# A change to a kernel

A Trainium2 kernel in Tile. Each change is traced through the code before it is run; then its result is given, and at the end why.

## The inputs

From the reference program:

~~~python
D_MODEL = 1024
BATCH = 1
SEQ = 512
DEPTH = 1
GRID_W = 64
MEM_LEN = 256
N_BRANCHES = 3
RET_HEADS = 4
RET_QK_DIM = 128
RET_V_DIM = 256
RET_CHUNK = 128
ROPE_BASE = 10000.0
NA_HEADS = 8
NA_HEAD_DIM = 64
NA_ROWS = 8
NA_COLS = 16
XA_HEADS = 4
XA_HEAD_DIM = 128
MOE_GROUPS = 4
MOE_EXPERTS_PER_GROUP = 4
MOE_TOP_K = 2
MOE_D_FF = 512
RMS_EPS = 1e-6
GN_EPS = 1e-5
RET_QK_WIDTH = RET_HEADS * RET_QK_DIM
RET_V_WIDTH = RET_HEADS * RET_V_DIM
NA_WIDTH = NA_HEADS * NA_HEAD_DIM
XA_WIDTH = XA_HEADS * XA_HEAD_DIM
IN_SPLITS = (RET_QK_WIDTH, RET_QK_WIDTH, RET_V_WIDTH, RET_V_WIDTH, NA_WIDTH, NA_WIDTH, NA_WIDTH, XA_WIDTH, N_BRANCHES * D_MODEL)
IN_WIDTH = 2 * RET_QK_WIDTH + 2 * RET_V_WIDTH + 3 * NA_WIDTH + XA_WIDTH + N_BRANCHES * D_MODEL
DEPTH_2 = 2
CTX_LEN = 256
ROPE_THETA = 10000.0
EPS = 1e-6
Q_BLOCK = 128
MLA_HEADS = 4
MLA_Q_RANK = 256
MLA_KV_RANK = 128
MLA_NOPE = 64
MLA_ROPE = 32
MLA_V = 64
DIFF_HEADS = 4
DIFF_QK = 32
DIFF_V = 2 * DIFF_QK
GQA_HEADS = 8
def setup_inputs(seed=0):
    out = dict(first_inputs(seed))
    for name, value in second_inputs(seed + 1).items():
        if name != "x":
            out[name + "_2"] = value
    return out
def setup_inputs(seed=0):
    import zlib
    import numpy as np
    out = dict(_drawn_inputs(seed))
    spreads = {}
    factors = {'ret_norm_gain': 14.223,
     'na_rpb': 12.648,
     'g_mem': 8.0,
     'b_router_group': 26.715,
     'b_router_expert': 22.706,
     'g_final': 2.79,
     'g_attn_pre_2': 3.048,
     'g_mla_q_2': 8.0,
     'g_mla_kv_2': 6.485,
     'lambda_q2_2': 4.429,
     'lambda_k2_2': 7.562,
     'g_diff_sub_2': 24.024,
     'g_gqa_q_2': 8.0,
     'g_gqa_k_2': 8.0,
     'g_ffn_post_2': 2.897,
     'g_ffn': 5.349,
     'g_attn_post_2': 4.95,
     'lambda_q1_2': 8.0,
     'lambda_k1_2': 8.0}
    for name, (base, spread) in spreads.items():
        noise = np.random.default_rng([zlib.crc32(name.encode()), seed]).standard_normal(out[name].shape)
        drawn = base * np.exp(spread * noise) if base else spread * noise
        out[name] = jnp.asarray(drawn.astype(out[name].dtype))
    for name, factor in factors.items():
        out[name] = (out[name] * factor).astype(out[name].dtype)
    return out
~~~

## The kernel

This version passes the check below. Parts that the changes do not touch are left out, as marked.

~~~python
import math
from contextlib import ExitStack, contextmanager
import numpy as np
import concourse.bass as bass
import concourse.tile as tile
from concourse import mybir
F = mybir.dt.float32
R = mybir.dt.float32r
I32 = mybir.dt.int32
AF = mybir.ActivationFunctionType
OP = mybir.AluOpType
AX = mybir.AxisListType
PSUM = bass.MemoryType.PSUM
# ... lines 14 to 28 left out
class Kern:
# ... lines 30 to 37 left out
    def pool(self, name, bufs=1, space=None):
        if space is None:
            return self.tc.tile_pool(name=name, bufs=bufs)
        return self.tc.tile_pool(name=name, bufs=bufs, space=space)
# ... lines 42 to 47 left out
        for name, at, k in chunks:
# ... lines 49 to 51 left out
    def raw(self, ap, n=2048):
        raw = self.wp.tile([128, 2048], F, name="raw", tag="raw", bufs=self.NRAW)
        self.nc.sync.dma_start(raw[:, :n], ap)
        return raw
    def pair(self, raw, n=2048, k=None, steps=1, pin=False, eng=None):
        nc = self.nc
        keep = self.tc.keep_in_program_order if pin else lambda x: x
        hi = self.wp.tile([128, 2048], R, name="whi", tag="whi", bufs=self.NW)
        lo = self.wp.tile([128, 2048], R, name="wlo", bufs=self.NW)
# ... lines 61 to 67 left out
    def split(self, hi, lo, src, scale=None, bias=None):
        nc = self.nc
        if scale is None:
            nc.scalar.activation(hi, src, AF.Copy)
            nc.vector.tensor_tensor(lo, src, hi.bitcast(F), op=OP.subtract)
        else:
            nc.scalar.activation(hi, src, AF.Copy, scale=scale)
            nc.vector.scalar_tensor_tensor(lo, src, scale, hi.bitcast(F), op0=OP.mult, op1=OP.subtract)
# ... lines 76 to 81 left out
    def psum(self, mm, big=0, words=1024, own=()):
        self._n = getattr(self, "_n", 0) + 1
        with self.pool("psum%d" % self._n, 1, PSUM) as p:
            self.ps, self.nmm, self.nbig, self.wbig, self.own = p, mm, big, words, dict(own)
            yield
    def mm(self, name="mm"):
        if name in self.own:
            return self.ps.tile([128, 512], F, name=name, tag=name, bufs=self.own[name])
        return self.ps.tile([128, 512], F, name=name, tag="mm", bufs=self.nmm)
# ... lines 91 to 95 left out
        return self.yp.tile([128, 6, 1024], dtype, name=name, tag="rows", bufs=1)
    def tr(self, out, in_):
        k = in_.shape[0]
        if in_.dtype == R:
            self.nc.tensor.transpose(out.bitcast(R), in_, self.identr[:k, :k])
        else:
            self.nc.tensor.transpose(out, in_, self.ident[:k, :k])
# ... lines 103 to 105 left out
    def bcast_rows(self, ap, n, parts=128):
# ... lines 107 to 130 left out
        self.ident = c.tile([128, 128], F, name="ident")
# ... lines 132 to 134 left out
        self.identr = c.tile([128, 128], R, name="identr")
# ... lines 136 to 147 left out
        self.NRAW, self.NW = 3, 3
        self.cp = es.enter_context(self.pool("consts"))
        self.wp = es.enter_context(self.pool("weights"))
# ... lines 151 to 193 left out
        row = self.s8("g_mix", [2048], F)
# ... lines 195 to 197 left out
        for _ in range(5):
# ... lines 199 to 208 left out
        raw, hi, lo = (self.wp.tile([128, 2048], d, name="first" + nm, tag=nm, bufs=b) for nm, d, b in
                       (("raw", F, self.NRAW), ("whi", R, self.NW), ("wlo", R, self.NW)))
# ... lines 211 to 249 left out
    def proj_b(self, g, evac, after=lambda t: None, before=()):
# ... lines 251 to 274 left out
    def retention(self):
# ... lines 276 to 284 left out
        def queries(c):
            for nm, g in (("q", 0), ("k", 2)):
                T = qk[nm, c] = self.s8(nm + "T", [2, 2, 512])
# ... lines 288 to 299 left out
                def turned(t, T=T, rows=rows):
                    pt = self.mm("rpt")[:, :256]
                    for h in range(2):
                        self.tr(pt[:, h * 128:(h + 1) * 128], rows[t][:, h, :])
                    ts = slice(t * 128, t * 128 + 128)
                    self.split(T[:, 0, :, ts], T[:, 1, :, ts], pt.rearrange("p (h t) -> p h t", h=2))
# ... lines 306 to 313 left out
        def scores(hd):
            E = self.ph.tile([128, 896], F, name="decay")
            nc.vector.tensor_scalar(E, diff, lg[:, hd:hd + 1], None, op0=OP.mult)
            nc.vector.scalar_tensor_tensor(E, diff, lg[:, 4 + hd:5 + hd], E, op0=OP.mult, op1=OP.min)
            nc.scalar.activation(E, E, AF.Exp)
            pps[hd] = [self.s8("rp", [2, 2, 512]) for _ in range(2)]
            q, k, h = qk["q", hd // 2], qk["k", hd // 2], hd % 2
            for j in range(4):
                js = slice(j * 128, j * 128 + 128)
                p = self.mm("rs")
                self.mm3(p, k[:, 0, h, js], k[:, 1, h, js], q[:, 0, h], q[:, 1, h], True, True)
                pf = self.t5("pf")
                nc.vector.scalar_tensor_tensor(pf, p, scale, E[:, (3 - j) * 128:(3 - j) * 128 + 512], op0=OP.mult, op1=OP.mult)
                pp = pps[hd][j // 2]
                self.split(pp[:, 0, j % 2], pp[:, 1, j % 2], pf)
# ... lines 329 to 358 left out
        q2 = sm.tile([128, 8], F, name="dec_q2")
        nc.vector.tensor_tensor(q2, q, q, op=OP.mult)
# ... lines 361 to 404 left out
        self.yp = self.es.enter_context(self.tc.tile_pool(name="rows", bufs=1, side="right"))
# ... lines 406 to 410 left out
    def branch_out(self, yT, nk, wname, gate_group, first=False, middle=lambda: None):
# ... lines 412 to 449 left out
    def neighbourhood(self):
# ... lines 451 to 454 left out
        T = {}
        for nm, gr in (("q", 12), ("k", 14)):
# ... lines 457 to 469 left out
        bias = {}
        def scores(i):
            hd, j = divmod(i, 2)
            if j == 0:
                bias[hd] = bt = self.ph.tile([128, 3, 256], F, name="nabias", bufs=2)
                nc.gpsimd.dma_start(bt.rearrange("p y n -> p (y n)"), ed.rearrange("a (r h) n -> h (a r) n", h=8)[hd])
                nc.vector.scalar_tensor_tensor(bt, bt, 8.0, mask, op0=OP.mult, op1=OP.add)
            f, ro = hd // 2, (hd % 2) * 64
            rs = slice(ro, ro + 64)
            p = self.mm("ns")
            sc = self.t5("nsc", F, (2, 256))
            m = self.small.tile([128, 2], F, name="smx")
            for a in range(2):
                b = 3 - 2 * j - a
                qs = slice(b * 128, b * 128 + 128)
                ks = slice(starts[3 - b], starts[3 - b] + 256)
                pa = p[:, a * 256:a * 256 + 256]
                self.mm3(pa, T["q"][0][rs, f, qs], T["q"][1][rs, f, qs], T["k"][0][rs, f, ks], T["k"][1][rs, f, ks], True, True)
                nc.vector.tensor_tensor_reduce(sc[:, a], pa, bias[hd][:, j + a], 0.125, -3.0e38, op0=OP.add, op1=OP.max,
                                               accum_out=m[:, a:a + 1])
            return sc, self.exps(sc, sc, m, 1.0)
# ... lines 491 to 504 left out
        rows = self.memory_rows()
        oT = self.rows_to_T(o[:, ::-1])
        self.branch_out(oT, 4, "w_na_o", 24, middle=lambda: self.memory_keys(rows))
    def exps(self, out, s, m, scale):
        nc = self.nc
        nm = self.small.tile([128, 2], F, name="snm")
        nc.vector.tensor_scalar(nm, m, -scale, None, op0=OP.mult)
        su = self.small.tile([128, 2], F, name="ssu")
        for a in range(2):
            nc.scalar.activation(out[:, a], s[:, a], AF.Exp, bias=nm[:, a:a + 1], scale=scale, accum_out=su[:, a:a + 1])
        rec = self.small.tile([128, 2], F, name="srec")
        nc.vector.reciprocal(rec, su)
        return rec
    def pairs(self, n, scores, values, *chunks):
        nc = self.nc
        probs = {i: scores(i) for i in range(2)}
        turned = {}
        for i in range(n + 1):
            if i + 2 < n:
                probs[i + 2] = scores(i + 2)
            if i < n:
                pr, rec = probs.pop(i)
# ... lines 527 to 541 left out
    def rows_to_T(self, o):
        oT = [[self.s8("oTh", [4, 512])], [self.s8("oTl", [4, 512])]]
# ... lines 544 to 551 left out
        rows = []
# ... lines 553 to 588 left out
    def memory_attention(self):
# ... lines 590 to 596 left out
        def scores(i):
            hd, j = divmod(i, 2)
            p = self.mm("xs")
            pv = p.rearrange("p (a k) -> p a k", a=2)
            for a in range(2):
                qs = slice((2 * j + a) * 128, (2 * j + a) * 128 + 128)
                self.mm3(pv[:, a], xh[:, hd, qs], xl[:, hd, qs], mk[:, 0, hd], mk[:, 1, hd], True, True)
            m = self.small.tile([128, 2], F, name="smx")
            nc.vector.tensor_reduce(m, pv, axis=AX.X, op=OP.max)
            pr = self.t5("xpr", F, (2, 256))
            return pr, self.exps(pr, pv, m, 128.0 ** -0.5)
# ... lines 608 to 619 left out
        oT = self.rows_to_T(o)
# ... lines 621 to 656 left out
    def moe(self):
# ... lines 658 to 677 left out
        L = ph.tile([128, 4, 20], F, name="rL")
# ... lines 679 to 686 left out
        def turned(t):
            if t >= 2:
                self.context_products(t - 2)
            for c in range(2):
                p = self.mm("trp")
                for k in range(4):
                    self.tr(p[:, k * 128:k * 128 + 128], hr[t][:, 0, (4 * c + k) * 128:(4 * c + k) * 128 + 128])
                o = hr[t][:, 1, 512 * c:512 * c + 512]
                if c == 0:
                    nc.scalar.activation(o, p, AF.Copy)
                else:
                    nc.vector.tensor_copy(o, p)
# ... lines 699 to 729 left out
        nc.vector.tensor_reduce(gw, dg, axis=AX.X, op=OP.add)
        nc.vector.reciprocal(gw, gw)
        el = L[:, :, 4:20].rearrange("p t (g e) -> p t g e", g=4)
        ogb = og[:, :, :, None].to_broadcast([128, 4, 4, 4])
        ex = T("rex", 4, 4, 4)
        nc.vector.tensor_tensor(ex, el, ogb, op=OP.mult)
# ... lines 736 to 740 left out
        m2, o2 = onehot(ig2, "r2")
# ... lines 742 to 750 left out
        A = T("rA", 3, 4, 16)
# ... lines 752 to 763 left out
        pc = self.mm("rcnt")
        nc.tensor.matmul(pc[:, :16], ltri[:, 128:256], C[:, 4], start=True, stop=True)
        self.context_products(4)
        rk = T("rrk", 4, 16)
# ... lines 768 to 827 left out
        for _ in range(4):
            self.fetch(self.s8("rawx", [2048], F))
        for _ in range(self.NRAW):
# ... lines 831 to 836 left out
        bufs = (ph.tile([128, 1], I32, name="pix"), *places(), self.s8("praw", [2048], F),
                [self.mm("pmm0"), self.mm("pmm1")])
# ... lines 839 to 905 left out
        def turned(t):
            if t == 0:
                hT.extend([self.s8("hTx", [4, 512]) for _ in range(2)] for _ in range(2))
            o = g2[t][:, 1]
            nc.vector.tensor_scalar(o, xr[t], r4[:, t:t + 1], None, op0=OP.mult)
            self.modulated(0, "a", t, o, hT, t * 128)
# ... lines 912 to 919 left out
    def gathered_T(self, xg):
        n = self.CAP
        xt = self.s8("xt", [2, 8, n])
        for c in range(2):
# ... lines 924 to 926 left out
            pv = p.rearrange("p (k s) -> p k s", k=4)
            self.split(xt[:, 0, 4 * c:4 * c + 4], xt[:, 1, 4 * c:4 * c + 4], pv)
        return xt
    def fetch(self, place=None, queue=None):
        nm = next(self.order, None)
# ... lines 932 to 934 left out
        if place is None:
            raw = self.raw(ap)
        else:
            raw = place
            (queue or self.nc.sync).dma_start(raw, ap)
        self.raws.append((raw, nm[3], place))
    def next_weight(self):
        raw, k, place = self.raws.pop(0)
# ... lines 943 to 946 left out
    def experts(self, idx, y_d, ahead, y15, middle, before_last):
# ... lines 948 to 979 left out
        def rows(e):
            if e < 16:
                nc.gpsimd.indirect_dma_start(out=xy[e % 2][:, 0], out_offset=None, in_=self.h_rows,
                                             in_offset=bass.IndirectOffsetOnAxis(ap=idx[:n, e:e + 1], axis=0))
        rows(0)
        for _ in range(2):
# ... lines 986 to 989 left out
        for e in range(16):
# ... lines 991 to 999 left out
            hd = [self.t5("hidT", R, (4, n)) for _ in range(2)]
            turn(hd, 0, g0)
            if prev is not None:
# ... lines 1003 to 1012 left out
        ahead.extend([self.next_weight() for _ in range(2)])
        self.first_w = {7: self.W(self.i["w_in2"][0, 7], k=8, pin=True)}
        down(*prev[:2], None)
    def expert_plain(self, e, j, bufs):
        nc = self.nc
        ix, xg, xt, hd, y, raw, ps = bufs
        nc.sync.dma_start(ix, self.idx_d[j][bass.ds(e, 1)].rearrange("a p -> p a"))
        nc.gpsimd.indirect_dma_start(out=xg, out_offset=None, in_=self.h_rows,
                                     in_offset=bass.IndirectOffsetOnAxis(ap=ix[:, :1], axis=0))
        for c in range(2):
            for k in range(4):
                self.tr(ps[0][:, k * 128:k * 128 + 128], xg[:, (4 * c + k) * 128:(4 * c + k + 1) * 128])
            nc.scalar.activation(xt[:, 4 * c:4 * c + 4], ps[0].rearrange("p (k s) -> p k s", k=4), AF.Copy)
        def load(name, c, k):
            nc.sync.dma_start(raw, self.i[name][bass.ds(e, 1), c].rearrange("a p n -> p (a n)"))
            return raw.rearrange("p (k n) -> p k n", k=k)
        for c in range(2):
            for i, nm in enumerate(("e_gate", "e_up")):
                w = load(nm, c, 8)
# ... lines 1032 to 1036 left out
            for k in range(2):
                self.tr(ps[0][:, k * 128:k * 128 + 128], g[:, k * 128:k * 128 + 128])
            nc.scalar.activation(hd[:, 2 * c:2 * c + 2], ps[0][:, :256].rearrange("p (k s) -> p k s", k=2), AF.Copy)
        for c in range(2):
            w = load("e_down", c, 4)
            for kt in range(4):
                nc.tensor.matmul(ps[0], hd[:, kt], w[:, kt], start=kt == 0, stop=kt == 3)
            nc.scalar.activation(y[:, c * 512:c * 512 + 512], ps[0], AF.Copy)
        nc.sync.dma_start(self.yo_d[bass.ds(e * 4 + j, 1)].rearrange("a p d -> p (a d)"), y)
    PQ, PK, PV, DQ, DK, DV, GQ, GK, GV, PN = 0, 384, 768, 1024, 1280, 1536, 1792, 2304, 2432, 2560
    def second_block(self):
        nc, tc = self.nc, self.tc
        self.c_d = tc.dram_tile([2, 128, 1024], F, name="c_d")
        with self.pool("b2c") as cp, self.pool("small2", 4) as self.small:
            self.bp = cp
# ... lines 1052 to 1058 stand in the diff
                        nc.sync.dma_start(self.o["dbg"][t * 128:(t + 1) * 128], yB[:, t])
                    return
                with self.pool("l_h") as hp, self.psum(6, own=dict(trp=2)):
                    hT = self.h_pair(hp)
                    self.attn_out(l, yB, hT, hp, nq)
                    self.ffn(l, hT, hp, nq)
                    if l == 0 and self.stop not in ("ao0", "fo0"):
                        with self.pool("l_p") as pp:
                            tmp = self.rows6("prj").rearrange("p a b -> p (a b)")
                            gq = tmp[:, :3840].rearrange("p (t h d) -> p t h d", t=6, h=10)
                            qa = tmp[:, 3840:5376].rearrange("p (t n) -> p t n", t=6)
                            self.project(1, hT, lambda name, shape, dtype=F: pp.tile([128] + shape, dtype, name=name), 4,
                                         lambda t: gq[:, t], lambda: qa,
                                         lambda: [pp.tile([128, 2, 768], R, name="fT%d" % i) for i in range(3)])
                if self.stop in ("ao%d" % l, "fo%d" % l):
                    return
    def ada(self):
# ... lines 1076 to 1083 left out
        one = cp.tile([1, 32], F, name="ones2")
# ... lines 1085 to 1088 left out
        for l in range(2):
# ... lines 1090 to 1093 left out
            ls = self.small.tile([128, 2], F, name="lams")
            nc.vector.tensor_reduce(ls, lp, axis=AX.X, op=OP.add)
            nc.scalar.activation(ls, ls, AF.Exp)
            nl = self.lam[:, l:l + 1]
            nc.vector.tensor_tensor(nl, ls[:, 1:2], ls[:, 0:1], op=OP.subtract)
            nc.vector.tensor_scalar(nl, nl, -(0.8 - 0.6 * math.exp(-0.3 * l)), None, op0=OP.add)
        yield
        for l in range(2):
            md = cp.tile([128, 48, 2], F, name="mod%d" % l)
            gd = self.tc.dram_tile([2, 2, 2, 512], F, name="gate_d%d" % l)
            for r in range(3):
                ps = self.mm("ada")
                w = self.wp.tile([128, 2048], F, name="raw", tag="raw", bufs=self.NRAW)
# ... lines 1107 to 1110 left out
                    w = self.wp.tile([128, 2048], F, name="raw", tag="raw", bufs=self.NRAW)
# ... lines 1112 to 1121 left out
                src = pt.rearrange("p (b j x) -> p j b x", b=4, j=4)[:, :, :, 0:2]
# ... lines 1123 to 1139 left out
        for _ in range(n):
# ... lines 1141 to 1154 left out
        self.nc.vector.tensor_scalar(out, rows, r, None, op0=OP.mult)
        self.modulated(l, which, t, out, hT, t * 128)
    def modulated(self, l, which, t, rows, hT, at):
        nc = self.nc
        A, md = self.preA[which, l], self.mod[l]
        sh, s = 0 if which == "a" else 24, t // 4
        for c in range(2):
# ... lines 1162 to 1166 left out
            for k in range(4):
                kt, ks = 4 * c + k, slice(k * 128, k * 128 + 128)
# ... lines 1169 to 1173 left out
            hi, lo = (h[c][:, :, at:at + 128] if isinstance(h, list) else h[:, 4 * c:4 * c + 4, at:at + 128] for h in hT)
# ... lines 1175 to 1182 left out
            w = self.wp.tile([128, 2048], F, name="raw", tag="raw", bufs=self.NRAW).rearrange("p (a n) -> p a n", a=2)
# ... lines 1184 to 1187 left out
    def post(self, l, which, t, o, ss, x, hT):
        nc = self.nc
        s1 = self.small.tile([128, 1], F, name="pss")
        nc.vector.tensor_reduce(s1, ss, axis=AX.X, op=OP.add)
        r = self.rinv(s1, 1, D, EPS, "post")
        last = l == 1 and which == "f"
# ... lines 1194 to 1230 left out
        self.p_d = self.tc.dram_tile([6, 128, self.PN], F, name="p_d")
# ... lines 1232 to 1235 left out
        rows = self.x6[:, 4:6]
# ... lines 1237 to 1285 left out
    def project(self, l, hT, new, nq, gq, qa, factors, stages=()):
        nc = self.nc
        p_d = self.p_d
        tiles = range(6) if l == 1 else range(4)
        def rows(g, tiles, evac, w=None):
            wh, wl = w or self.W(self.i["w_in2"][l, g], k=8, steps=4 if g > 4 else 1)
            for t in tiles:
                p = self.mm("prj")[:, :256]
                ts = slice(t * 128, t * 128 + 128)
                for kt in range(8):
                    hi, lo = (h[kt // 4][:, kt % 4, ts] if isinstance(h, list) else h[:, kt, ts] for h in hT)
                    self.mm3(p, hi, lo, wh[:, kt], wl[:, kt], kt == 0, kt == 7)
                evac(t, p)
            return wh, wl
# ... lines 1300 to 1320 left out
        first = ((7, ev_g), (5, ev_q(0)), (6, ev_q(1)))
# ... lines 1322 to 1362 left out
        def differential(g, col):
            def ev(t, p):
                o = self.t5("drow", F, (8, 32))
                if t < 4:
                    self.rope2(o, p.rearrange("p (h d) -> p h d", h=8), rope_s[:, t, 0], rope_s[:, t, 1], 8, 32)
                else:
                    nc.scalar.activation(o.rearrange("p h d -> p (h d)"), p, AF.Copy)
                out(t, col, o.rearrange("p h d -> p (h d)"))
            rows(g, range(4) if g == 2 else tiles, ev)
        differential(2, self.DQ)
        self.ahead(("w_in2", (l, 3), 8))
        *qT, kT = factors()
        for t0 in (0, 4):
            n = min(4, 6 - t0)
            c = slice(t0 * 128, (t0 + n) * 128)
            for k in range(3):
                if k < 2 and t0 >= nq:
                    continue
                p = self.mm("trp")
                for t in range(n):
                    src = qa[:, t0 + t, k * 128:k * 128 + 128] if k < 2 else kv[:, t0 + t, :128]
                    self.tr(p[:, t * 128:t * 128 + 128], src)
                if k < 2:
                    self.split(qT[0][:, k, c], qT[1][:, k, c], p[:, :n * 128], self.vec("g_mla_q", 2 * l + k))
                else:
                    self.split(kT[:, 0, c], kT[:, 1, c], p[:, :n * 128], self.vec("g_mla_kv", l))
        wh, wl = self.W(self.i["w_qb"][l], n=768, k=2)
        for t in range(nq):
            p = self.mm("qb")[:, :384]
            ts = slice(t * 128, t * 128 + 128)
            for k in range(2):
                self.mm3(p, qT[0][:, k, ts], qT[1][:, k, ts], wh[:, k], wl[:, k], k == 0, k == 1)
            pv = p.rearrange("p (h d) -> p h d", h=4)
            o = self.t5("qrow", F, (4, 96))
            n = 64 if t < 4 else 96
            nc.scalar.activation(o[:, :, :n], pv[:, :, :n], AF.Copy)
            if t < 4:
                self.rope2(o[:, :, 64:], pv[:, :, 64:], rope_s[:, t, 0], rope_s[:, t, 1], 4, 32)
            out(t, self.PQ, o.rearrange("p h d -> p (h d)"))
        wh, wl = self.W(self.i["w_kvb"][l], n=512)
        for t in range(6):
            p = self.mm("kvb")
            ts = slice(t * 128, t * 128 + 128)
            self.mm3(p, kT[:, 0, ts], kT[:, 1, ts], wh, wl, True, True)
            pv = p.rearrange("p (h d) -> p h d", h=4)
            o = self.t5("krow", F, (4, 96))
            pe = kv[:, t:t + 1, 128:]
            if t < 4:
                pe = self.small.tile([128, 1, 32], F, name="kpe", bufs=2)
                self.rope2(pe, kv[:, t:t + 1, 128:], rope_s[:, t, 0], rope_s[:, t, 1], 1, 32)
            nc.scalar.activation(o[:, :, :64], pv[:, :, :64], AF.Copy)
            nc.vector.tensor_copy(o[:, :, 64:], pe.to_broadcast([128, 4, 32]))
            out(t, self.PK, o.rearrange("p h d -> p (h d)"))
            v = self.t5("kvrow", F, (4, 64))
            nc.scalar.activation(v, pv[:, :, 64:], AF.Copy)
# ... lines 1418 to 1424 stand in the diff
        def turned(name):
# ... lines 1426 to 1432 stand in the diff
            for a, h0, n, col in ((0, 0, 8, self.GQ), (1, 8, 2, self.GK)):
                if a == 0 and t >= nq:
                    continue
                g = gq(t)[:, h0:h0 + n]
                (nc.vector if a else nc.gpsimd).tensor_tensor(g, g, r[:, t, h0:h0 + n, None].to_broadcast([128, n, 64]), op=OP.mult)
                o = self.t5("grow", F, (n, 64))
                if t < 4:
                    self.rope2(o, g, tb[:, a, t, 0], tb[:, a, t, 1], n, 64, nc.vector if a else nc.gpsimd)
                else:
                    nc.vector.tensor_tensor(o, g, gg[:, a:a + 1, :].to_broadcast([128, n, 64]), op=OP.mult)
                out(t, col, o.rearrange("p h d -> p (h d)"))
        differential(3, self.DK)
        while True:
            try:
                next(gen)
            except StopIteration as e:
                self.unit0 = e.value
                break
        def ev_v(t, p):
            o = self.t5("vrow")[:, :256]
# ... lines 1453 to 1473 stand in the diff
            for t in range(m):
# ... lines 1475 to 1501 stand in the diff
        nl = self.lam[:, l:l + 1]
        gd = self.small.tile([128, 64], F, name="gdiff", bufs=1)
        nc.gpsimd.dma_start(gd, self.bcast_rows(self.i["g_diff"][l], 64))
        ds = self.small.tile([128, 6, 4], F, name="diff_ss")
        self.pairs8 = []
# ... lines 1507 to 1525 stand in the diff
                               for nm, col, nt in (("q", self.DQ, nq), ("k", self.DK, 6))], self.values(ap, self.DV + 64 * h)
                rq = shared["d"][0][0]
# ... lines 1528 to 1553 stand in the diff
            if h == 0:
# ... lines 1555 to 1566 stand in the diff
            st = ap.tile([128, 6, 2, 64], R, name="gqst", tag="st", bufs=3)
# ... lines 1568 to 1575 stand in the diff
            for s in range(2):
                units.append((lambda h=h, s=s: diff(h, s), diff_ev(h, s)))
        for g in range(2):
            for h in range(4):
                units.append((lambda g=g, h=h: gqa(g, h), self.scaled(yB, 512 + 256 * g + 64 * h, nq)))
        self.pipeline(units, nq, ap)
        nc.vector.tensor_scalar(gd, gd, 1.0 - lam_init, None, op0=OP.mult)
        r = self.rinv(ds[:, :nq].rearrange("p a b -> p (a b)"), 4 * nq, 64, EPS, "dif").rearrange("p (a b) -> p a b", b=4)
        for t in range(nq):
# ... lines 1585 to 1596 stand in the diff
            if u not in gens:
                gens[u] = units[u][0]()
            while steps is None or steps > 0:
                try:
                    next(gens[u])
                except StopIteration as e:
# ... lines 1603 to 1691 stand in the diff
                while len(parts) > self.LAG:
# ... lines 1693 to 1710 stand in the diff
        def evac(kt, t0, n, p):
            c = slice(t0 * 128, (t0 + n) * 128)
            self.split(hT[0][:, kt, c], hT[1][:, kt, c], p)
        self.transpose_rows([yB[:, t] for t in range(nq)], nq, None, evac)
        o = yB
        ss = self.small.tile([128, 6, 4], F, name="oss")
        weight = lambda c: self.W(self.i["w_out2"][l, c], k=8)
        def mms(p, w, t, kt):
            ts = slice(t * 128, t * 128 + 128)
            self.mm3(p, hT[0][:, kt, ts], hT[1][:, kt, ts], w[0][:, kt], w[1][:, kt], kt == 0, kt == 7)
        gt = self.gates(l, "a", nq, hp)
        def take(p, t, c):
            cs = slice(c * 256, c * 256 + 256)
# ... lines 1724 to 1726 left out
        ps = [self.mm("wo")[:, :256] for _ in range(nq)]
        for kt in range(8):
            for t in range(nq):
                mms(ps[t], w, t, kt)
# ... lines 1731 to 1733 left out
        for t in range(nq):
            p = self.mm("wo")[:, :256]
            for kt in range(8):
                mms(p, w, t, kt)
# ... lines 1738 to 1742 left out
        def products(t):
            for c in (2, 3):
                p = self.mm("wo")[:, :256]
                for kt in range(8):
                    mms(p, ws[c - 2], t, kt)
                take(p, t, c)
        self.skew(nq, products, lambda t: turns.append(self.post(l, "a", t, o[:, t], ss[:, t], xs[t], hT)),
                  lambda t: turns[t]())
    def ffn(self, l, hT, hp, nq):
        nc = self.nc
        T = nq * 128
        acc = self.rows6("acc")
        ss = self.small.tile([128, 6, 2], F, name="fss2")
        weight = lambda g: self.W(self.i["f_down"][l, g], k=2)
        def down(t, parts, last=False):
            ts = slice(t * 128, t * 128 + 128)
            for c in range(2):
                cs = slice(c * 512, c * 512 + 512)
# ... lines 1761 to 1772 left out
        with self.pool("f_w") as fp:
            hids, begun = [], []
            for g in range(11):
# ... lines 1776 to 1778 left out
                N = 256 if g == 0 else 512
# ... lines 1780 to 1801 left out
            parts = [(hids[g], weight(g)) for g in (9, 10)]
# ... lines 1803 to 1818 left out
def _tables():
    f = np.float32
    t = np.arange(512)
    row, col = (t % 8).astype(f), (t // 8).astype(f)
# ... lines 1823 to 1831 left out
    parts = []
# ... lines 1833 to 1841 left out
    for ty, (qb, kb) in enumerate(((48, 32), (16, 8), (0, 0))):
        for qq in range(16):
            st = min(max(qb + qq - 8, 0), 48) - kb
# ... lines 1845 to 1881 left out
    for nm in ("gate", "up"):
# ... lines 1883 to 1917 left out
~~~

## The check

Each version is built for the chip and then run in the instruction-level simulator with its race detector on. The run must end, and the outputs must be finite and agree with the reference within bounds. A version can fail by a data race, a semaphore race, a deadlock, NaN or inf, wrong values, a read of memory that it has not written, or a refusal by the build. The simulator fills memory that was never written with NaN and refuses most reads of bytes that still belong to an earlier tile. Tile gives a tile its slot at its first write; tiles of one tag take their slots in the order in which the code first writes them, while other ready work may be reordered; a deadlock over slots is found when the kernel is built.

## Change 1, to the kernel above

~~~diff
--- before.py
+++ after.py
@@ -1052,7 +1052,7 @@
             for l in range(2):
                 nq = 6 - 2 * l
                 yB = self.rows6("yB")
-                with self.pool("l_at") as ap, self.psum(1, 2, own=dict(pv=1, tp=3)):
+                with self.pool("l_at") as ap, self.psum(1, 1, own=dict(st=2, pv=2, tp=2)):
                     self.attention(l, yB, ap, nq)
                 if self.stop == "at%d" % l:
                     for t in range(nq):
@@ -1418,7 +1418,7 @@
             out(t, self.PV, v.rearrange("p h d -> p (h d)"))
         self.ahead(("w_in2", (l, 4), 8))
         raw = self.wp.tile([128, 2048], F, name="raw", tag="raw", bufs=self.NRAW)
-        at = iter((0, 576, 1152))
+        at = iter((0, 576, 1164))
         def place(name, n):
             c = next(at)
             return raw[:, c:c + 6 * n].rearrange("p (t n) -> p t n", t=6)
@@ -1426,7 +1426,7 @@
             t = self.wp.tile([128, 2, 768], R, name=name, tag="w" + name[-2:], bufs=self.NW)
             return [t[:, 0], t[:, 1]]
         gen = self.mla(0, nq, place, turned,
-                       lambda: self.wp.tile([128, 6, 128], R, name="vp", tag="raw", bufs=self.NRAW))
+                       lambda: self.wp.tile([128, 6, 130], R, name="vp", tag="raw", bufs=self.NRAW))
         next(gen)
         r = self.rinv(gs.rearrange("p a b -> p (a b)"), 60, 64, EPS, "gqa").rearrange("p (a b) -> p a b", a=6)
         for t in range(6):
@@ -1453,21 +1453,23 @@
             nc.scalar.activation(o, p, AF.Copy)
             out(t, self.DV, o)
         rows(4, tiles, ev_v)
-    def load_rows(self, pool, name, col, n, tiles=6, tag="rw"):
-        r = pool.tile([128, 6, n], F, name=name, tag=tag, bufs=4 if tag == "rw" else 2)
-        self.nc.sync.dma_start(r[:, :tiles], self.p_d[0:tiles, :, col:col + n].rearrange("t p n -> p t n"))
+    def load_rows(self, pool, name, col, n, tiles=6, tag="rw", pad=0):
+        r = pool.tile([128, 6, n + pad], F, name=name, tag=tag, bufs=4)
+        self.nc.sync.dma_start(r[:, :tiles, :n], self.p_d[0:tiles, :, col:col + n].rearrange("t p n -> p t n"))
         return r
     def values(self, pool, col):
-        r = self.load_rows(pool, "vr", col, 64, tag="vr")
-        return self.value_pair(r, pool.tile([128, 6, 128], R, name="vp", bufs=3))
+        r = self.load_rows(pool, "vr", col, 64, tag="vr", pad=2)
+        return self.value_pair(r, pool.tile([128, 6, 130], R, name="vp", bufs=4))
     def value_pair(self, r, v):
         nc = self.nc
-        nc.vector.tensor_copy(v[:, :, :64], r)
-        nc.gpsimd.tensor_tensor(v[:, :, 64:], r, v[:, :, :64].bitcast(F), op=OP.subtract)
-        return v
-    def to_T(self, pool, name, src, nt, n):
-        nc = self.nc
-        o = pool.tile([128, 768], R, name=name, tag="t3", bufs=8)
+        nc.vector.tensor_copy(v[:, :, 64:128], r[:, :, :64])
+        nc.gpsimd.tensor_tensor(v[:, :, :64], r[:, :, :64], v[:, :, 64:128].bitcast(F), op=OP.subtract)
+        nc.gpsimd.memset(v[:, :, 128:130].bitcast(F), 1.0)
+        nc.gpsimd.memset(r[:, :, 64:66], 1.0)
+        return v, r
+    def to_T(self, pool, name, src, nt, n, again=None):
+        nc = self.nc
+        o = pool.tile([128, 768], R, name=name, tag="t3", bufs=12)
         for t0 in range(0, nt, 4):
             m = min(4, nt - t0)
             p = self.mm("tp")
@@ -1475,27 +1477,32 @@
                 self.tr(p[:n, t * 128:t * 128 + 128], src(t0 + t))
             c = slice(t0 * 128, (t0 + m) * 128)
             nc.scalar.activation(o[:n, c], p[:n, :m * 128], AF.Copy)
+            if again is not None:
+                nc.vector.tensor_copy(again[:64, c], p[:64, :m * 128])
             yield
         return o
     def mla(self, h, nq, rows, turned, pair):
         nc = self.nc
         r = {}
-        for nm, col, n, nt in (("q", self.PQ + 96 * h, 96, nq), ("k", self.PK + 96 * h, 96, 6), ("v", self.PV + 64 * h, 64, 6)):
-            r[nm] = rows("m%srow" % nm, n)
-            nc.sync.dma_start(r[nm][:, :nt], self.p_d[0:nt, :, col:col + n].rearrange("t p n -> p t n"))
+        for nm, col, n, pad, nt in (("q", self.PQ + 96 * h, 96, 0, nq), ("k", self.PK + 96 * h, 96, 2, 6),
+                                    ("v", self.PV + 64 * h, 64, 2, 6)):
+            r[nm] = rows("m%srow" % nm, n + pad)
+            nc.sync.dma_start(r[nm][:, :nt, :n], self.p_d[0:nt, :, col:col + n].rearrange("t p n -> p t n"))
+        nc.gpsimd.memset(r["k"][:, :, 96:98], 1.0)
         v = self.value_pair(r["v"], pair())
         yield
         hi, lo = turned("mhi"), turned("mlo")
-        for j, (nm, nt) in enumerate((("q", nq), ("k", 6))):
+        for j, (nm, nt, n) in enumerate((("q", nq, 96), ("k", 6, 97))):
             for t0 in range(0, nt, 4):
                 m = min(4, nt - t0)
                 p = self.mm("tp")
                 for t in range(m):
-                    self.tr(p[:96, t * 128:t * 128 + 128], r[nm][:, t0 + t])
+                    self.tr(p[:n, t * 128:t * 128 + 128], r[nm][:, t0 + t, :n])
                 c = slice(t0 * 128, (t0 + m) * 128)
-                self.split(hi[j][:96, c], lo[j][:96, c], p[:96, :m * 128], 1.0 / math.sqrt(96) if nm == "q" else None)
+                self.split(hi[j][:n, c], lo[j][:n, c], p[:n, :m * 128], 1.0 / math.sqrt(96) if nm == "q" else None)
                 yield
-        return [(hi[0], hi[1], 96), (hi[0], lo[1], 96), (lo[0], hi[1], 96)], v
+        return dict(first=(hi[0], hi[1], 96), row=96, late=hi[0], v=v, plain=(),
+                    passes=[(hi[1], hi[0], 97), (lo[1], hi[0], 96), (hi[1], lo[0], 96)])
     def attention(self, l, yB, ap, nq):
         nc = self.nc
         lam_init = 0.8 - 0.6 * math.exp(-0.3 * l)
@@ -1507,19 +1514,22 @@
         for _ in range(2):
             hi, lo = (self.wp.tile([128, 4, 512], R, name="pe" + nm, tag="w" + nm, bufs=self.NW) for nm in ("hi", "lo"))
             self.pairs8 += [(hi[:, j], lo[:, j]) for j in range(4)]
-        raw = self.wp.tile([128, 4, 512], F, name="pe", tag="raw", bufs=self.NRAW)
-        self.copies = [raw[:, j] for j in range(4)]
-        self.fold = ap.tile([128, 64], F, name="fold")
-        nc.vector.tensor_tensor(self.fold, self.ident[:, :64], self.ident[:, 64:], op=OP.add)
+        self.negmax = {}
+        for row in (96, 64):
+            self.negmax[row] = []
+            for j in range(2):
+                mz = ap.tile([128, 6, row + 2], R, name="mz%d%d" % (row, j))
+                nc.gpsimd.memset(mz.bitcast(F), 0.0)
+                self.negmax[row].append(mz)
         units = []
         shared = {}
         def mla(h):
             if h == 0:
                 return self.unit0
             return (yield from self.mla(
-                h, nq, lambda name, n: ap.tile([128, 6, n], F, name=name, tag="rw" if n == 96 else "vr", bufs=4 if n == 96 else 2),
-                lambda name: [ap.tile([128, 768], R, name=name, tag="t3", bufs=8) for _ in range(2)],
-                lambda: ap.tile([128, 6, 128], R, name="vp", bufs=3)))
+                h, nq, lambda name, n: ap.tile([128, 6, n], F, name=name, tag="rw" if n > 66 else "vr", bufs=4),
+                lambda name: [ap.tile([128, 768], R, name=name, tag="t3", bufs=12) for _ in range(2)],
+                lambda: ap.tile([128, 6, 130], R, name="vp", bufs=4)))
         def diff(h, s):
             if s == 0:
                 shared["d"] = [self.load_rows(ap, "d%srow" % nm, col + 64 * h, 64, nt)
@@ -1528,26 +1538,34 @@
                 nc.scalar.activation(rq[:, :nq], rq[:, :nq], AF.Copy, scale=1.0 / math.sqrt(32))
             (rq, rk), v = shared["d"]
             T = []
-            for nm, r, nt in (("q", rq, nq), ("k", rk, 6)):
-                st = ap.tile([128, 6, 3, 32], R, name="d%sst" % nm, tag="st", bufs=3)
+            for nm, r, nt, n in (("q", rq, nq, 96), ("k", rk, 6, 97)):
+                sx = ap.tile([128, 6, 98], R, name="d%sst" % nm, tag="st", bufs=3)
+                st = sx[:, :, :96].rearrange("p t (a d) -> p t a d", a=3)
                 hi, lo = (slice(0, 2), 2) if nm == "q" else (slice(0, 3, 2), 1)
                 rr = r[:, :nt, 32 * s:32 * s + 32]
                 nc.vector.tensor_copy(st[:, :nt, hi], rr[:, :, None, :].to_broadcast([128, nt, 2, 32]))
                 nc.gpsimd.tensor_tensor(st[:, :nt, lo], rr, st[:, :nt, 0].bitcast(F), op=OP.subtract)
+                if nm == "k":
+                    nc.gpsimd.memset(sx[:, :, 96:98].bitcast(F), 1.0)
                 yield
-                T.append((yield from self.to_T(ap, "d%sT" % nm, lambda t, st=st: st[:, t].rearrange("p a d -> p (a d)"), nt, 96)))
+                T.append((yield from self.to_T(ap, "d%sT" % nm, lambda t, sx=sx, n=n: sx[:, t, :n], nt, n)))
             q, k = T
-            return [(q, k, 96)], v
+            return dict(first=(q, k, 96), row=96, late=q, passes=[(k, q, 97)], v=v, plain=(2, 5))
         def diff_ev(h, s):
-            def ev(rec, p):
-                y = yB[:, :nq, 256 + 64 * h:320 + 64 * h]
+            y = yB[:, :nq, 256 + 64 * h:320 + 64 * h]
+            place = []
+            def ev(t0, rec, o):
                 if s == 0:
-                    nc.vector.tensor_tensor(y, p, rec, op=OP.mult)
+                    nc.gpsimd.tensor_tensor(y[:, t0:t0 + 2], o, rec, op=OP.mult)
                     return
-                o2 = ap.tile([128, 6, 64], F, name="do2", bufs=1)[:, :nq]
-                nc.vector.tensor_tensor(o2, p, rec, op=OP.mult)
+                if not place:
+                    place.append(ap.tile([128, 6, 64], F, name="do2", bufs=2)[:, :nq])
+                o2 = place[0]
+                nc.gpsimd.tensor_tensor(o2[:, t0:t0 + 2], o, rec, op=OP.mult)
+                if t0 + 2 < nq:
+                    return
                 nc.vector.scalar_tensor_tensor(y, o2, nl, y, op0=OP.mult, op1=OP.add)
-                nc.vector.tensor_tensor(o2, y, y, op=OP.mult)
+                nc.gpsimd.tensor_tensor(o2, y, y, op=OP.mult)
                 nc.vector.tensor_reduce(ds[:, :nq, h], o2, axis=AX.X, op=OP.add)
             return ev
         def gqa(g, h):
@@ -1555,12 +1573,13 @@
                 r = self.load_rows(ap, "gkr", self.GK + 64 * g, 64)
                 v = self.values(ap, self.GV + 64 * g)
                 k1 = ap.tile([128, 6, 2, 64], R, name="gk1", tag="st", bufs=3)
-                k2 = ap.tile([128, 6, 64], R, name="gk2", tag="st", bufs=3)
+                k2 = ap.tile([128, 6, 66], R, name="gk2", tag="st", bufs=3)
                 nc.vector.tensor_copy(k1, r[:, :, None, :].to_broadcast([128, 6, 2, 64]))
-                nc.gpsimd.tensor_tensor(k2, r, k1[:, :, 0].bitcast(F), op=OP.subtract)
+                nc.gpsimd.tensor_tensor(k2[:, :, :64], r, k1[:, :, 0].bitcast(F), op=OP.subtract)
+                nc.gpsimd.memset(k2[:, :, 64:66].bitcast(F), 1.0)
                 yield
                 T1 = yield from self.to_T(ap, "gkT1", lambda t: k1[:, t].rearrange("p c d -> p (c d)"), 6, 128)
-                T2 = yield from self.to_T(ap, "gkT2", lambda t: k2[:, t], 6, 64)
+                T2 = yield from self.to_T(ap, "gkT2", lambda t: k2[:, t, :65], 6, 65)
                 shared["g"] = T1, T2, v
             T1, T2, v = shared["g"]
             r = self.load_rows(ap, "gqr", self.GQ + 256 * g + 64 * h, 64, nq)
@@ -1568,8 +1587,9 @@
             nc.vector.tensor_copy(st[:, :nq, 0], r[:, :nq])
             nc.gpsimd.tensor_tensor(st[:, :nq, 1], r[:, :nq], st[:, :nq, 0].bitcast(F), op=OP.subtract)
             yield
-            q1 = yield from self.to_T(ap, "gqT1", lambda t: st[:, t].rearrange("p c d -> p (c d)"), nq, 128)
-            return [(q1, T1, 128), (q1, T2, 64)], v
+            q2 = ap.tile([128, 768], R, name="gqT2", tag="t3", bufs=12)
+            q1 = yield from self.to_T(ap, "gqT1", lambda t: st[:, t].rearrange("p c d -> p (c d)"), nq, 128, q2)
+            return dict(first=(q1, T1, 128), row=64, late=q2, passes=[(T1, q1, 128), (T2, q2, 65)], v=v, plain=(2, 5))
         for h in range(4):
             units.append((lambda h=h: mla(h), self.scaled(yB, 64 * h, nq)))
         for h in range(4):
@@ -1585,12 +1605,12 @@
             y = yB[:, t, 256:512].rearrange("p (h d) -> p h d", h=4)
             nc.vector.tensor_tensor(y, y, r[:, t, :, None].to_broadcast([128, 4, 64]), op=OP.mult)
             nc.vector.tensor_tensor(y, y, gd[:, None, :].to_broadcast([128, 4, 64]), op=OP.mult)
-    SPLITS = (1, 0, 1, 0, 1, 0, 1)
-    LAG = 5
+    HIGH = (1, 0, 0, 1, 0, 0, 1)
+    LAG = 4
     def pipeline(self, units, nq, ap):
         nc = self.nc
-        groups = [(0, 4, 0)] + ([(4, 2, 4)] if nq > 4 else [])
-        ready, gens, probs, parts, folds = {}, {}, {}, [], []
+        groups = [(0, 0, 6), (2, 0, 6)] + ([(4, 4, 6)] if nq > 4 else [])
+        ready, gens, parts = {}, {}, []
         def prepare(u, steps):
             if u >= len(units) or u in ready:
                 return
@@ -1603,89 +1623,91 @@
                     ready[u] = e.value
                     return
                 steps = steps and steps - 1
-        def scores(u):
+        def maxima(u):
             prepare(u, None)
-            passes = ready[u][0]
-            m = self.small.tile([128, 6], F, name="smx")
-            su = self.small.tile([128, 6], F, name="ssum")
-            P = {}
-            def mms(p, t, a, b):
-                qs = slice(t * 128, t * 128 + 128)
-                for j, (q, k, rows) in enumerate(passes):
-                    nc.tensor.matmul(p, q[:rows, qs], k[:rows, a:b], start=j == 0, stop=j == len(passes) - 1)
+            q, k, rows = ready[u]["first"]
+            row, late = ready[u]["row"], ready[u]["late"]
+            mz = self.negmax[row][0]
+            self.negmax[row].append(self.negmax[row].pop(0))
             for t in range(4):
                 p = self.big("sn")
-                mms(p[:, :512], t, 0, 512)
-                mms(p[:, 512:768], t, 512, 768)
-                nc.vector.tensor_reduce(m[:, t:t + 1], p[:, :768], axis=AX.X, op=OP.max, negate=True)
-                P[t] = ap.tile([128, 768], F, name="pn", bufs=6)
+                qs = slice(t * 128, t * 128 + 128)
+                for a, b in ((0, 512), (512, 768)):
+                    nc.tensor.matmul(p[:, a:b], q[:rows, qs], k[:rows, a:b], start=True, stop=True)
+                nc.vector.tensor_reduce(mz[:, t, row:row + 1], p[:, :768], axis=AX.X, op=OP.max, negate=True)
                 yield
-                nc.scalar.activation(P[t], p[:, :768], AF.Exp, bias=m[:, t:t + 1], accum_out=su[:, t:t + 1])
             if nq > 4:
                 p = self.big("sn")[:, :512].rearrange("p (a k) -> p a k", a=2)
                 for a in range(2):
-                    mms(p[:, a], 4 + a, 512, 768)
-                nc.vector.tensor_reduce(m[:, 4:6], p, axis=AX.X, op=OP.max, negate=True)
-                pc = ap.tile([128, 2, 256], F, name="pc", bufs=2)
+                    nc.tensor.matmul(p[:, a], q[:rows, 512 + a * 128:640 + a * 128], k[:rows, 512:768], start=True, stop=True)
+                nc.vector.tensor_reduce(mz[:, 4:6, row], p, axis=AX.X, op=OP.max, negate=True)
                 yield
-                for a in range(2):
-                    t = 4 + a
-                    P[t] = pc[:, a]
-                    nc.scalar.activation(P[t], p[:, a], AF.Exp, bias=m[:, t:t + 1], accum_out=su[:, t:t + 1])
-            rec = self.small.tile([128, 6, 1], F, name="srec")
-            nc.vector.reciprocal(rec[:, :nq, 0], su[:, :nq])
-            probs[u] = P, rec
-        def turned(u):
-            P, rec = probs.pop(u)
-            o = ap.tile([128, 768], F, name="oT", bufs=2)
-            for t0, n, k0 in groups:
-                N = n * 128
-                for k in range(k0, 6, 512 // N):
-                    p = self.mm("tp")
-                    for a in range(512 // N):
-                        for t in range(n):
-                            self.tr(p[:, a * N + t * 128:a * N + t * 128 + 128], P[t0 + t][:, (k + a - k0) * 128:(k + a - k0) * 128 + 128])
-                    eh, el = self.pairs8[0]
-                    self.pairs8.append(self.pairs8.pop(0))
-                    if self.SPLITS[6 if t0 else k]:
-                        e = self.copies[0]
-                        self.copies.append(self.copies.pop(0))
-                        nc.scalar.activation(e, p, AF.Copy)
-                        nc.vector.tensor_copy(eh, e)
+            for t0 in range(0, nq, 4):
+                n = min(4, nq - t0)
+                p = self.mm("tp")
+                for t in range(n):
+                    nc.tensor.matmul(p[:row + 1, t * 128:t * 128 + 128], mz[:, t0 + t, :row + 1], self.identr, start=True, stop=True)
+                nc.scalar.activation(late[row:row + 1, t0 * 128:(t0 + n) * 128], p[row:row + 1, :n * 128], AF.Copy)
+                yield
+        def exps(u):
+            i = 0
+            passes, plain = ready[u]["passes"], ready[u]["plain"]
+            for t0, k0, k1 in groups:
+                qs = slice(t0 * 128, t0 * 128 + 256)
+                for k in range(k0, k1, 2):
+                    p = self.mm("st")
+                    for a in range(2):
+                        ks = slice((k + a) * 128, (k + a) * 128 + 128)
+                        for j, (kT, qT, rows) in enumerate(passes):
+                            nc.tensor.matmul(p[:, a * 256:a * 256 + 256], kT[:rows, ks], qT[:rows, qs], start=j == 0,
+                                             stop=j == len(passes) - 1)
+                    if i in plain:
+                        e, eh, el = ap.tile([128, 512], F, name="pf", bufs=3), None, None
+                        nc.scalar.activation(e, p, AF.Exp)
+                    else:
+                        e = ap.tile([128, 512], F, name="pe", bufs=5)
+                        nc.scalar.activation(e, p, AF.Exp)
+                        eh, el = self.pairs8[0]
+                        self.pairs8.append(self.pairs8.pop(0))
+                        if self.HIGH[i]:
+                            nc.scalar.activation(eh, e, AF.Copy)
+                        else:
+                            nc.vector.tensor_scalar(eh, e, 1.0, None, op0=OP.mult)
                         nc.gpsimd.tensor_tensor(el, e, eh.bitcast(F), op=OP.subtract)
-                    else:
-                        self.split(eh, el, p)
-                    parts.append((u, t0, N, k, k0, eh, el, o, rec))
+                    parts.append((u, t0, k, k0, k1, e, eh, el))
+                    i += 1
                     yield
         def products():
-            u, t0, N, k, k0, eh, el, o, rec = parts.pop(0)
-            v = ready[u][1]
+            u, t0, k, k0, k1, e, eh, el = parts.pop(0)
+            v, vf = ready[u]["v"]
             if k == k0:
                 self.pv = self.mm("pv")
-            p = self.pv[:, :N]
-            for a in range(512 // N):
-                for e in (eh, el):
-                    nc.tensor.matmul(p, v[:, k + a], e[:, a * N:a * N + N], start=k == k0 and a == 0 and e is eh,
-                                     stop=k + a == 5 and e is el)
-            if k + 512 // N < 6:
+            pv = self.pv[:, :260].rearrange("p (t n) -> p t n", t=2)
+            def add(o, lhs, rhs, first, last):
+                nc.tensor.matmul(o, lhs, rhs, start=first, stop=last, skip_group_check=True)
+            for a in range(2):
+                for t in range(2):
+                    c = slice(a * 256 + t * 128, a * 256 + t * 128 + 128)
+                    first, last = k == k0 and a == 0 and t == 0, k + 2 == k1 and a == 1
+                    if eh is None:
+                        add(pv[:, t, 64:130], e[:, c], vf[:, k + a, :66], first, last)
+                    else:
+                        add(pv[:, t], eh[:, c], v[:, k + a], first, False)
+                        add(pv[:, t, 64:130], el[:, c], v[:, k + a, 64:130], False, last)
+            if k + 2 < k1:
                 return
-            nc.scalar.activation(o[:, t0 * 128:t0 * 128 + N], p, AF.Copy)
-            if t0 + N // 128 < nq:
-                return
-            folds.append([1, u, o, rec])
-        def fold():
-            _, u, o, rec = folds.pop(0)
-            pf = self.mm("tp")[:, :nq * 64].rearrange("p (t d) -> p t d", t=nq)
-            for t in range(nq):
-                nc.tensor.matmul(pf[:, t], o[:, t * 128:t * 128 + 128], self.fold, start=True, stop=True)
-            units[u][1](rec[:, :nq].to_broadcast([128, nq, 64]), pf)
+            rec = self.small.tile([128, 2, 1], F, name="srec")
+            nc.vector.reciprocal(rec, pv[:, :, 128:129])
+            o = ap.tile([128, 2, 64], F, name="oS", bufs=3)
+            nc.vector.tensor_tensor(o, pv[:, :, :64], pv[:, :, 64:128], op=OP.add)
+            units[u][1](t0, rec.to_broadcast([128, 2, 64]), o)
         def step(g):
             return next(g, self) is not self
-        for _ in scores(0):
+        for _ in maxima(0):
             prepare(1, 1)
         for u in range(len(units)):
-            B = turned(u)
-            A = scores(u + 1) if u + 1 < len(units) else None
+            B = exps(u)
+            A = maxima(u + 1) if u + 1 < len(units) else None
             while A or B:
                 if B and not step(B):
                     B = None
@@ -1693,18 +1715,12 @@
                     products()
                 if A and not step(A):
                     A = None
-                if folds:
-                    folds[0][0] -= 1
-                    if folds[0][0] < 0:
-                        fold()
                 prepare(u + 2, 1)
         while parts:
             products()
-        while folds:
-            fold()
     def scaled(self, yB, c, nq):
-        def ev(rec, p):
-            self.nc.vector.tensor_tensor(yB[:, :nq, c:c + 64], p, rec, op=OP.mult)
+        def ev(t0, rec, o):
+            self.nc.gpsimd.tensor_tensor(yB[:, t0:t0 + 2, c:c + 64], o, rec, op=OP.mult)
         return ev
     def attn_out(self, l, yB, hT, hp, nq):
         nc = self.nc
~~~

### Trace

1. Hunks in order.
 - PSUM pool: from `big`=2, `pv=1, tp=3` to `big`=1, `st=2, pv=2, tp=2`.
 - `project`: the third place moves to 1164; `vp` widens to 130 columns.
 - `load_rows`/`values`/`value_pair`: padding columns, ones, order lo|hi|ones, return value `(v, r)`.
 - `to_T`: tag `t3` grows to 12 slots, with an optional second copy `again`.
 - `mla`, `diff`, `gqa`: a ones row on the key side, and a `late` row on the query side.
 - `attention`: `copies` and `fold` go; `negmax` tiles `mz` come; evacuations take `t0` and multiply by `rec` on GpSimd.
 - `pipeline`: `scores`/`turned`/`fold` become `maxima`/`exps`/`products`; tags `pe`, `pf`, `oS` are new, and `pn`, `pc`, `oT` go.

2. Is there room in PSUM? `big` has 1024 words, 4 KiB, so two banks once; `st` 2, `pv` 2 and `tp` 2 make eight banks. The printed names inside this pool are `sn` (big), `tp`, `st` and `pv`; tag `mm` is not written by any of them. The total is 8 of 8, the same as the former 4+1+3.

3. Do the places in `raw` overlap? q uses 6·96=576 words at 0; k uses 6·98=588 at 576, ending at 1164; v uses 6·66=396 at 1164, ending at 1560. All lie below 2048, so `iter((0, 576, 1164))` settles it.

4. Is every padding column written before it is read? For mla k, `memset(r["k"][:, :, 96:98], 1.0)` precedes the transposes of `:97`. For diff k, `memset(sx[:, :, 96:98].bitcast(F), 1.0)` does; diff q is turned with n=96 only. For gqa, `k2[:, :, 64:66]` is set, and `:65` is turned. For v, columns 128:130 of `v` and 64:66 of `r` are set in `value_pair`. The plain product reads `vf[:, k + a, :66]`, all written: 64 by DMA, 2 by memset. `mz` is zeroed whole, then column `row` is overwritten for t=0..nq-1.

5. Is the late row right? For mla, `matmul(p[:row + 1, ...], mz[:, t0 + t, :row + 1], self.identr)` gives a 97×128 transpose; partition 96 holds the negated maxima. The copy goes to `late[96:97]`, and partition 96 is a legal quadrant start; 64 is too for gqa. For mla and diff `maxima(u)` reads `q[:96]`, and for gqa it reads `q1` while the late row goes to `q2`, so the row is not read early. `exps(u)` begins only after the loop that exhausted `A = maxima(u)`, or for u=0 after the `for _ in maxima(0)` loop. For gqa the pass `(T2, q2, 65)` reads `q2[:64]`, written by `again[:64, c]`, and row 64, written late. Ones times the negated maximum enters exactly one pass in each variant. The maximum of the hi products is approximate, but a shift common to numerator and denominator cancels.

6. Are the blocks walked fully? With nq=6 the groups are (0,0,6), (2,0,6), (4,4,6): i=0,1,2 then 3,4,5, then 6. `HIGH` has seven entries. `plain=(2,5)` names k=4 of the first two groups, so a plain block never opens a group. With nq=4, i ends at 5. Queries 4 and 5 see keys 512..767 only, as in `maxima`.

7. Could the accumulation bits go wrong? `pv` is 260 words, one bank. The first matmul has `first` true for a=0, t=0 with `eh`; it clears the bits of the whole 2 KiB bank. The t=1 columns 130..259 then find clear bits and overwrite. `el` adds onto 64:130, whose bits are set. This is the disjoint-column idiom the Trainium skill's PSUM page allows. At the last block `eh is None`, and only 64:130 is added; columns 0:64 keep the sum of eh·vlo.

8. Slots. `LAG` is 4, so about five parts are outstanding; `pairs8` has eight entries, `pe` has 5 slots and is read only by the split, and `pf` has 3 with a plain block every third one. The first `pf` is consumed well before a fourth is written. `raw` of the project step now lives until unit 0's plain products, since `vf` is its view; together with `vp` it holds two of `NRAW` slots. The later users of that tag are left out here, as is the whole of SBUF usage, so neither total can be formed.

9. The evacuation is next. `self.pv = self.mm("pv")` is a PSUM tile, and `pv = self.pv[:, :260].rearrange(...)`. `nc.vector.reciprocal(rec, pv[:, :, 128:129])` has one PSUM input, which is fine. Then: `nc.vector.tensor_tensor(o, pv[:, :, :64], pv[:, :, 64:128], op=OP.add)`. How many tensor inputs are in PSUM? Both. Neither is a pointer scalar: each is [128, 2, 64].

10. Is that legal? The Trainium skill's PSUM page says that a VectorE instruction may take at most one tensor input from PSUM, and that with two the second reads as zeros with no error on the chip. The former evacuation had `p` in PSUM and `rec` in SBUF, one input. The former `fold` added the two halves by a matmul, which avoided this shape; that block is removed. No printed line copies either half to SBUF first.

11. What follows? If the operand check is made at build, the build refuses. If the operation is modelled as the chip does it, `o` holds only eh·vlo, the small rounding part, and every attention row is near zero: wrong values. It is executed for each group of each unit, on every schedule. If neither is modelled, the sum is the correct one.

12. Remaining places. `units[u][1](t0, ...)` on GpSimd reads `o` and `rec` in SBUF and writes `yB`; no PSUM operand. `diff_ev` finishes when `t0 + 2 == nq`, with the earlier slices written; `place` is per unit. The memsets through `.bitcast(F)` on R tiles write 0.0 and 1.0, which are exact in any rounding; whether a builder check on the producer's type applies is not shown by the Trainium skill.

13. Weighing. The arithmetic, the late row, the bank accumulation and the slots all trace cleanly. One fault stands on every schedule: two PSUM tensor inputs on one VectorE add. An illegal operand is met first at the build, ahead of the wrong values it would give in a run. The forecast is a refusal by the build, with wrong values next, and a pass if the rule is not enforced.

Verdict before the run: the build refuses it (chance of passing: 24 in 100).

### Result

The version was refused by the build.

~~~text
AssertionError: tensor_tensor: in0 and in1 cannot both be in PSUM; an instruction reads at most one non-scalar input from PSUM (copy one to SBUF first)
  line 1056, in second_block: self.attention(l, yB, ap, nq)
  line 1601, in attention: self.pipeline(units, nq, ap)
  line 1715, in pipeline: products()
  line 1702, in products: nc.vector.tensor_tensor(o, pv[:, :, :64], pv[:, :, 64:128], op=OP.add)
~~~

## Trying a fix

Step 9 of the trace found this fault. In line 1702, in0 is `pv[:, :, :64]` and in1 is `pv[:, :, 64:128]`, both from the `pv` PSUM bank. A repair can bring one half into SBUF before the add; no other printed line adds two PSUM operands.

~~~diff
--- before.py
+++ after.py
@@ -1700,5 +1700,6 @@
             nc.vector.reciprocal(rec, pv[:, :, 128:129])
             o = ap.tile([128, 2, 64], F, name="oS", bufs=3)
-            nc.vector.tensor_tensor(o, pv[:, :, :64], pv[:, :, 64:128], op=OP.add)
+            nc.vector.tensor_copy(o, pv[:, :, 64:128])
+            nc.vector.tensor_tensor(o, pv[:, :, :64], o, op=OP.add)
             units[u][1](t0, rec.to_broadcast([128, 2, 64]), o)
         def step(g):
~~~

The copy puts the high half into `o`, and the add then has one PSUM and one SBUF input. It writes `o` over the same elements it reads, and needs no further tile. What remains is what the refusal hid: the `diff` and `gqa` units were not yet built, SBUF space and the `raw` slots cannot be totalled, and columns 0:64 of `pv` never receive a `stop`. A pass is somewhat likelier than not. Chance of passing: 64 in 100.

The patched version was refused by the build.

~~~text
ValueError: Not enough space for pool "l_at" with 101 kb per partition, max_allocated=0 in MemoryType.SB. There was 90.46875 kb per partition left
  Pool allocated at kernel.py:1055
  line 1932, in kernel: _build(nc, arrays, {"out": (512, 1024)})
  line 1926, in _build: Kern(tc, ins, oa, stop).build()
  line 160, in build: es.close()
~~~

### A second try, on top of the first

The first fault is gone; a second one that it hid now shows. Pool `l_at` asks for 101 kb per partition, and 90.46875 kb is left. The count, rounded to 32 bytes: `mz` 7936, `rw` 9472, `vr` 6400, `vp` 12544, twelve `t3` 36864, `st` 9216, `do2` 3072, `pf` 6144, five `pe` 10240 and `oS` 1536, in all 103424 bytes, exactly 101 kb. Against 92640 bytes, 10784 must go. The change moved the copies out of their `raw` tile into `pe`, and doubled `do2`. A repair can put `pe` back into one `raw` tile of four views, saving 10240, and `do2` back to one slot, saving 1536. Cutting `t3` would touch slots that three prepared units hold.

~~~diff
--- before.py
+++ after.py
@@ -1515,4 +1515,6 @@
             hi, lo = (self.wp.tile([128, 4, 512], R, name="pe" + nm, tag="w" + nm, bufs=self.NW) for nm in ("hi", "lo"))
             self.pairs8 += [(hi[:, j], lo[:, j]) for j in range(4)]
+        raw = self.wp.tile([128, 4, 512], F, name="pe", tag="raw", bufs=self.NRAW)
+        self.copies = [raw[:, j] for j in range(4)]
         self.negmax = {}
         for row in (96, 64):
@@ -1560,5 +1562,5 @@
                     return
                 if not place:
-                    place.append(ap.tile([128, 6, 64], F, name="do2", bufs=2)[:, :nq])
+                    place.append(ap.tile([128, 6, 64], F, name="do2", bufs=1)[:, :nq])
                 o2 = place[0]
                 nc.gpsimd.tensor_tensor(o2[:, t0:t0 + 2], o, rec, op=OP.mult)
@@ -1666,5 +1668,6 @@
                         nc.scalar.activation(e, p, AF.Exp)
                     else:
-                        e = ap.tile([128, 512], F, name="pe", bufs=5)
+                        e = self.copies[0]
+                        self.copies.append(self.copies.pop(0))
                         nc.scalar.activation(e, p, AF.Exp)
                         eh, el = self.pairs8[0]
~~~

The pool falls to 91648 bytes, 89.5 kb, under 90.46875. The `raw` tile holds one slot through attention, as before the change; unit 0 has no plain blocks, so the project step's `raw` tile is free after its splits. Each view of `pe` is used only by its own split, and `do2` is done at each unit's end. The units are all traced now. Slot deadlocks and the simulator's view of `pv` remain open, but a pass is likelier. Chance of passing: 69 in 100.

The patched version passed the check.

The pass confirms that `l_at` fits at 91648 bytes and that the copy to SBUF is accepted; the patched version was not run on a chip. The patch cures both faults and keeps the change. It gives up the fifth `pe` slot and the second `do2` slot, and keeps one slot of tag `raw` for the four views. The hunks of the second patch were run only together; by the count neither saving alone, 10240 or 1536 bytes, reaches the 10784 that must go. That tag `raw` has a slot for the views rests partly on left-out lines, since its other users are not all printed; only the pass shows it. No other printed add takes two PSUM inputs.

## Why change 1 failed

Two rules decide the case. A VectorE instruction may take at most one tensor input from PSUM. This comes from the build's message, and the Trainium skill's PSUM page states the same limit. The earlier kernel met no such case: its `fold` summed the halves by a matmul against `self.fold`, and its evacuations multiplied the PSUM operand `p` by `rec`, which is in SBUF.

The second rule is that each tag of a pool takes its slots times its widest tile, and that the sum must fit in what the enclosing pools leave. The earlier `l_at` had eight `t3`, two `vr` and three `vp` slots, one `do2` and no `mz`, and its copies lay in `raw`, outside the pool. By the same count it took about 84 kb.

The build refuses both failing forms, so no program of them exists and nothing reaches a chip.

The trace in hindsight. The forecast of a refusal was right. Steps 9 and 10 decided it: both operands were placed in PSUM and the one-input rule was applied. The result settles the doubt in step 11 whether the builder checks the operands.

Step 13 is wrong that one fault stands and that the slots trace cleanly: the pool `l_at` did not fit either. Step 8 left SBUF space open on left-out lines. The space left around the pool does rest on them, but the pool's own total can be formed from the printed tiles, and set against the earlier pool's it shows a growth of about 17 kb. That growth was the warning to give.

Another point of step 8 is false: unit 0 is `mla(0)`, whose `plain=()` gives it no plain products, so `vf` is never read there. The project step's `raw` is last used by `value_pair` and the transposes, and only `vp` lives on to unit 0's products. Step 7's last block with `eh is None` likewise holds only for the first two groups of `diff` and `gqa` units.

Recounted: the banks come to 2+2+2+2=8; the places end at 576, 1164 and 1560, below 2048; the blocks are i=0 to 6 with nq=6 and 0 to 5 with nq=4; `pv` is 260 words. Step 12's memsets through `.bitcast(F)` remain in the patched version, which passed.

To carry over. When a change gives a VectorE instruction more than one tensor input, as where an add replaces a matmul fold, trace each input to its pool: at most one may lie in PSUM, and pointer scalars do not count. When it also adds tiles or slots, sum the pool's tags before and after, even where the space around the pool is not shown.
